# A change to a kernel

A Trainium2 kernel in raw Bass. Each change is traced through the code before it is run; then its result is given, and at the end why.

## The inputs

From the reference program:

~~~python
D_MODEL = 1024
BATCH = 1
SEQ = 256
DEPTH = 1
N_MIXERS = 3
N_LAYERS_A = len(range(0, DEPTH, N_MIXERS))
N_LAYERS_B = len(range(1, DEPTH, N_MIXERS))
N_LAYERS_C = len(range(2, DEPTH, N_MIXERS))
RMS_EPS = 1e-6
N_MOD = 6
FFN_HIDDEN = -(-8 * D_MODEL // (3 * 256)) * 256
NSA_HEAD_DIM = 64
NSA_HEADS = D_MODEL // NSA_HEAD_DIM
NSA_KV_GROUPS = 4
NSA_HEADS_PER_GROUP = NSA_HEADS // NSA_KV_GROUPS
CMP_LEN = 32
CMP_STRIDE = 16
CMP_HIDDEN = 2 * NSA_HEAD_DIM
SEL_LEN = 64
SEL_TOPK = 16
WINDOW = 512
NSA_Q_BLOCK = SEL_LEN
NSA_SCALE = NSA_HEAD_DIM ** -0.5
SEL_BIG = 1e9
NSA_IN = NSA_HEADS * NSA_HEAD_DIM + 6 * NSA_KV_GROUPS * NSA_HEAD_DIM + 3 * NSA_HEADS
RWKV_HEAD_DIM = 64
RWKV_HEADS = D_MODEL // RWKV_HEAD_DIM
DECAY_LORA = 64
AAA_LORA = 64
GATE_LORA = 128
RWKV_GN_EPS = 64e-5
POOL_WINDOWS = (2, 4, 8, 16)
POOL_GROUPS = len(POOL_WINDOWS)
POOL_GROUP_DIM = D_MODEL // POOL_GROUPS
kernel_name = "hybrid_nsa_rwkv7_pool_adaln_trunk"
~~~

The reference program's inputs, by name, type and shape:

~~~text
x: float32 [1, 256, 1024]
c: float32 [1, 1024]
ada_w: float32 [1, 1024, 6144]
ada_b: float32 [1, 6144]
norm_mix_w: float32 [1, 1024]
norm_ffn_w: float32 [1, 1024]
ffn_w_gate: float32 [1, 1024, 2816]
ffn_w_up: float32 [1, 1024, 2816]
ffn_w_down: float32 [1, 2816, 1024]
nsa_w_in: float32 [1, 1024, 2608]
nsa_cmp_pos: float32 [1, 2, 32, 64]
nsa_cmp_w1: float32 [1, 2, 2048, 128]
nsa_cmp_w2: float32 [1, 2, 128, 64]
nsa_qk_norm: float32 [1, 4, 64]
nsa_w_out: float32 [1, 1024, 1024]
rwkv_mu: float32 [0, 6, 1024]
rwkv_w_rkv: float32 [0, 3, 1024, 1024]
rwkv_w0: float32 [0, 1024]
rwkv_wd_a: float32 [0, 1024, 64]
rwkv_wd_b: float32 [0, 64, 1024]
rwkv_a0: float32 [0, 1024]
rwkv_wa_a: float32 [0, 1024, 64]
rwkv_wa_b: float32 [0, 64, 1024]
rwkv_wg_a: float32 [0, 1024, 128]
rwkv_wg_b: float32 [0, 128, 1024]
rwkv_k_k: float32 [0, 1024]
rwkv_k_a: float32 [0, 1024]
rwkv_r_k: float32 [0, 16, 64]
rwkv_ln_w: float32 [0, 1024]
rwkv_ln_b: float32 [0, 1024]
rwkv_w_out: float32 [0, 1024, 1024]
pool_w: float32 [0, 4, 256, 256]
pool_b: float32 [0, 1024]
pool_scale: float32 [0, 1024]
~~~

## The kernel

This version passes the check below. Parts that the changes do not touch are left out, as marked.

~~~python
from contextlib import ExitStack
import concourse.bass as bass
from concourse import mybir
F32 = mybir.dt.float32
F32R = mybir.dt.float32r
ALU = mybir.AluOpType
ACT = mybir.ActivationFunctionType
AX_X = mybir.AxisListType.X
P = 128
MASKED = 1e30
HUGE = 3e38
EPS = 1e-6
# ... lines 13 to 19 left out
def trunk_kernel(nc, x, c, ada_w, ada_b, norm_mix_w, norm_ffn_w, w_gate, w_up, w_down,
                 w_in, cmp_pos, cmp_w1, cmp_w2, qk_norm, w_out, out):
    _, SEQ, D = x.shape
    F = w_gate.shape[2]
    DK = qk_norm.shape[2]
    H = w_out.shape[1] // DK
    G = (w_in.shape[2] - H * DK - 3 * H) // (6 * DK)
    HG = H // G
    L = cmp_pos.shape[2]
    STRIDE = L // 2
    NC = (SEQ - L) // STRIDE + 1
    TT = SEQ // P
    KD = D // P
    NP = G // 2
    QD, KV = H * DK, G * DK
    NB = D // 512
    NJ = F // 256
    SCALE = float(DK) ** -0.5
    assert TT == 2 and KD == 8 and NP == 2 and DK == 64 and HG == 4 and L == 32 and F == NJ * 256
    HALF = 1024
    NRAW, NRING = 3, 6
    START = {"c": 0, "s": 4, "w": 8, "gates": 12, "q0": 14, "q1": 18, "out": 22}
    FFN0 = START["out"] + KD
    COLUMN = {"q0": 0, "q1": NP * HG * DK, "c": QD, "s": QD + 2 * KV, "w": QD + 4 * KV, "gates": QD + 6 * KV}
    NAT = {("s", 0): 0, ("s", 1): 1, ("w", 0): 2, ("w", 1): 3, ("q0", 0): 4, ("q0", 1): 5, ("q1", 0): 6, ("q1", 1): 7}
    ROOT = {use: n for n, use in enumerate(
        ["x", ("s", 0), ("s", 1), ("w", 0), ("w", 1), "kc", ("q0", 0), ("q0", 1), ("q1", 0), ("q1", 1),
# ... lines 47 to 53 left out
    def slot_of(j, what):
        if isinstance(j, int):
            return half_at(j, what) % NRING
        return (FFN0 + 5 + BLOCK.index(what)) % NRING
# ... lines 58 to 71 stand in the diff
        if m == Q1_STEP:
            order += [("q", 1, 0), ("q", 1, 1)]
        if m == NS // 2:
            order += [("cs", 1, 0), ("cs", 1, 1)]
# ... lines 76 to 81 left out
    T_AT = {use: n for n, use in enumerate(order)}
    with ExitStack() as ctx:
        def sem(name):
            return ctx.enter_context(nc.semaphore(name))
# ... lines 86 to 92 left out
        def at(name, shape, offset, dt=F32):
            return nc.alloc_sbuf_tensor_at(name, shape, dt, offset=offset)
        def sb(name, shape, dt=F32):
            offset = here[0]
            here[0] += sized(shape)
            return at(name, shape, offset, dt)
        def region(nbytes):
            offset = here[0]
            here[0] += nbytes
            return offset
# ... lines 103 to 114 left out
        c_rep = sb("c_rep", [P, KD, 32])
        rows = sb("rows", [P, 2, 512])
        ada_bias = sb("ada_bias", [P, 512])
        sums = sb("sums", [P, 12, 8])
# ... lines 119 to 121 left out
        qk_col = sb("qk_col", [P, 4])
# ... lines 123 to 129 left out
        qk_nat = sb("qk_nat", [4, 2, DK])
        pos_nat = sb("pos_nat", [2 * STRIDE, 2, DK])
        gel = sb("gel", [P, 2, 60])
        gel_t = sb("gel_t", [P, 2, 60])
        kcT = sb("kcT", [P, G * NC])
        kc_nat = sb("kc_nat", [G * NC, 2, DK])
        vc = sb("vc", [NC, G, DK])
        cmask = sb("cmask", [P, TT * HG, NC])
        cbias = sb("cbias", [P, NP, 2, TT * HG, NC])
        cprob = sb("cprob", [P, NP, 2 * TT * HG, NC])
        cstat = sb("cstat", [P, 4, 2 * TT * HG])
        cdist = sb("cdist", [P, TT, NC])
        kT = sb("kT", [P, NP, 2, SEQ])
        v_nat = sb("v_nat", [P, TT, 2, KV])
        r_q = region(4096)
        q_nat = at("q_nat", [P, TT, 512], r_q)
        gates_t = at("gates_t", [3 * H, SEQ], r_q)
        gm_b = at("gm_b", [P, D], r_q)
        r_qT = region(8192)
        qT = at("qT", [P, NP, TT, HG, P], r_qT)
        r_bias = region(16384)
        bias = at("bias", [P, H, 2 * P], r_bias)
        gf_b = at("gf_b", [P, D], r_bias)
# ... lines 153 to 164 stand in the diff
        h_f = at("h_f", [P, KD, SEQ], r_p + 8192)
        NLATE = (4, 3)
        ada_l = [[at(f"ada_late{g}_{i}", [P, 4, 256], (r_p, r_h)[g] + 4096 * i) for i in range(NLATE[g])] for g in range(2)]
        r_pt = region(24576)
# ... lines 169 to 174 stand in the diff
        act_hi = at("act_hi", [P, 2, 256], r_pt + 6144, F32R)
        act_lo = at("act_lo", [P, 2, 256], r_pt + 8192, F32R)
        mixed = at("mixed", [P, 2, 512], r_pt + 10240)
        assert here[0] <= nc.sbuf_usable_end, here[0]
        bank = [ctx.enter_context(nc.psum_tensor(f"bank{i}", [P, 512], F32)) for i in range(8)]
# ... lines 180 to 186 stand in the diff
        consts = sem("consts")
        bias_ready = sem("bias_ready")
        dve = sem("dve")
        own = sem("own")
        pool = sem("pool")
        c_tanh, c_ready, sq_x = sem("c_tanh"), sem("c_ready"), sem("sq_x")
        params_t, cols_ready = sem("params_t"), sem("cols_ready")
        x2_ready, x2_squared, xn2_act = sem("x2_ready"), sem("x2_squared"), sem("xn2_act")
        var_ready, root_ready = sem("var_ready"), sem("root_ready")
        xn_ready, xnT, gates_done = sem("xn_ready"), sem("xnT"), sem("gates_done")
        ada_used, rows_ready, mix_cols = sem("ada_used"), sem("rows_ready"), sem("mix_cols")
        hf_ready, hhi_ready, h_ready = sem("hf_ready"), sem("hhi_ready"), sem("h_ready")
        copied, squared, scaled = sem("copied"), sem("squared"), sem("scaled")
        gates_ready = sem("gates_ready")
        t_filled, t_drained = sem("t_filled"), sem("t_drained")
        gel_sq, gel_in, gel_tanh, gel_ready, kc_sum, kc_ready = (sem(n) for n in ("gel_sq", "gel_in", "gel_tanh", "gel_ready", "kc_sum", "kc_ready"))
        s_ready, max_ready, exp_ready, weight_ready, p_ready = (sem(n) for n in ("s_ready", "max_ready", "exp_ready", "weight_ready", "p_ready"))
        cs_ready, ce_ready, cp_ready = sem("cs_ready"), sem("ce_ready"), sem("cp_ready")
        pv_done, ohi_ready, o_ready = sem("pv_done"), sem("ohi_ready"), sem("o_ready")
        late_used = sem("late_used")
        y_done = sem("y_done")
        xn2_ready, xn2T, h2f_ready, h2hi_ready, h2_ready = (sem(n) for n in ("xn2_ready", "xn2T", "h2f_ready", "h2hi_ready", "h2_ready"))
        th_ready, act_ready, ahi_ready, a_ready = (sem(n) for n in ("th_ready", "act_ready", "ahi_ready", "a_ready"))
        y2_done, out_ready, out_done = sem("y2_done"), sem("out_ready"), sem("out_done")
        def unit_of(n):
            return n // 2
        def raw_half(n, width=HALF):
            return raw[:, unit_of(n) % NRAW, (n % 2) * width:(n % 2 + 1) * width]
        def raw_ffn(what):
            slot = (START["out"] + KD) // 2 % NRAW + "GUD".index(what[0])
# ... lines 217 to 227 left out
        def width_of(n):
            return KD // 2 * 3 * H if START["gates"] <= n < START["q0"] else HALF
        block = ctx.enter_context(nc.Block())
        @block.sync
        def _(sp):
            for t in range(TT):
                sp.dma_start(x_sb[:, t, :], x[0, t * P:(t + 1) * P, :]).then_inc(x_in[t], 16)
            ada_v = ada_w[0].rearrange("(p k) n -> p k n", k=KD)
            def load(u, src, cols_of=2 * HALF, shape=None):
                dst = raw[:, u % NRAW, 0:cols_of]
                if shape:
                    dst = dst.rearrange("p (k n) -> p k n", n=shape)
                sp.dma_start(dst, src).then_inc(raw_in[u % NRAW], 16)
            def free(u):
# ... lines 242 to 250 stand in the diff
                free(u)
                if name == "gates":
                    load(u, w_in_v[:, :, COLUMN[name]:COLUMN[name] + 3 * H], KD * 3 * H, 3 * H)
                else:
                    load(u, w_in_v[:, 4 * part:4 * part + 4, COLUMN[name]:COLUMN[name] + 512], shape=512)
            def load_out(part):
# ... lines 257 to 260 left out
                for a in range(2):
                    sp.dma_start(raw[64 * a:64 * a + 64, u % NRAW, :].rearrange("p (i n) -> p i n", i=2),
                                 v[pr, a, :, i:i + 2, :]).then_inc(raw_in[u % NRAW], 8 * 2)
            def load_late(q):
                g, h, k = q // 16, q // 8 % 2, q % 8
                n, slot = q % 16, q % 16 % NLATE[g]
                if n >= NLATE[g]:
                    sp.wait_ge(late_used, q - NLATE[g] + 1)
                elif g == 0:
                    sp.wait_ge(h_ready, 4)
                else:
                    sp.wait_ge(used, START["out"])
                src = ada_v[:, k, 2048 * (g + 1):2048 * (g + 2)].rearrange("p (j n) -> p j n", j=4)[:, :, 256 * h:256 * h + 256]
                sp.dma_start(ada_l[g][slot][:], src).then_inc(late_in[g][slot], 16)
            for part in range(2):
# ... lines 276 to 281 stand in the diff
            for q in range(2):
                load_late(q)
            load_in("s", 1)
            for q in range(2, 5):
# ... lines 286 to 300 left out
            for part in range(2):
                load_in("q1", part)
            for part in range(3):
                load_out(part)
            def load_ffn(j, what):
                if isinstance(j, int) and j == 0:
                    free(FFN0 // 2 + "GUD".index(what))
                else:
                    last = {"G": (j - 1, "G1"), "U": (j - 1, "U1"), "D": (j, "D1")}[what]
                    if isinstance(j, int) and j == 1 and what != "D":
                        sp.wait_ge(lo_done, half_at(0, last[1]) + 1)
                    else:
                        jj, w = last
                        sp.wait_ge(lo_done, FFN0 + 5 + 6 * (jj - 1) + BLOCK.index(w) + 1)
# ... lines 315 to 322 left out
                sp.dma_start(dst, src).then_inc(raw_in[slot], 16)
# ... lines 324 to 335 left out
            for tt in range(TT):
                for nb in range(NB):
                    sp.wait_ge(out_ready, tt * NB + nb + 1)
                    sp.dma_start(out[0, tt * P:(tt + 1) * P, nb * 512:nb * 512 + 512],
                                 out_sb[:, tt, nb * 512:nb * 512 + 512]).then_inc(out_done, 16)
            sp.wait_ge(out_done, 16 * TT * NB)
        @block.gpsimd
        def _(gp):
            g = nc.gpsimd
            n_pool = [0]
            def link(ins):
                n_pool[0] += 1
                ins.then_inc(pool, 1)
                gp.wait_ge(pool, n_pool[0])
# ... lines 350 to 354 left out
            def root(use, n, parts=P):
                k = ROOT[use]
                gp.wait_ge(var_ready, k + 1)
                g.tensor_tensor(roots[0:parts, k, 0:n], sums[0:parts, k, 0:n], minus_half[0:parts, 0:n], ALU.pow).then_inc(root_ready, 1)
# ... lines 359 to 367 left out
            link(g.memset(cmask[:], 1.0))
            g.affine_select(out=cmask[:].rearrange("p (t i) n -> p t i n", t=TT), in_=cmask[:].rearrange("p (t i) n -> p t i n", t=TT),
                            compare_op=ALU.is_ge, fill=0.0, base=1 - L, pattern=[[P, TT], [0, HG], [-STRIDE, NC]], channel_multiplier=1)
            for pr in range(NP):
                v = cbias[:, pr].rearrange("p a (t i) n -> p a t i n", t=TT)
                for a in range(2):
                    last = g.affine_select(out=v[:, a], in_=v[:, a], compare_op=ALU.is_ge, fill=MASKED, base=1 - L,
                                           pattern=[[P, TT], [0, HG], [-STRIDE, NC]], channel_multiplier=1)
            link(last)
            gp.wait_ge(ada_used, KD)
            link(g.iota(bias[:, H - 1, :], pattern=[[-1, 2 * P]], base=P, channel_multiplier=1,
                        allow_small_or_imprecise_dtypes=True))
            for h in range(H):
                last = g.tensor_scalar(bias[:, h, :], bias[:, H - 1, :], slope[h], 0.0, ALU.mult, ALU.add)
            link(last)
# ... lines 383 to 386 left out
            root(("s", 0), G)
            root(("s", 1), G)
            root(("w", 0), G)
            root(("w", 1), G)
            root("kc", 1, G * NC)
            root(("q0", 0), 2 * HG)
            root(("q0", 1), 2 * HG)
            def normalise(m):
                n = P * (STEPS[m][1] + 1)
                gp.wait_ge(weight_ready, m + 1)
                for ab in range(4):
                    last = g.tensor_scalar(prob[:, m % 4, ab, 0:n], prob[:, m % 4, ab, 0:n], weight[:, m % 4, ab:ab + 1], 1.0,
# ... lines 399 to 405 stand in the diff
            root(("x2", 0), 1)
            root(("x2", 1), 1)
        @block.scalar
        def _(act):
            s = nc.scalar
            act.dma_start(cols[:, C_IN, :], c[0].rearrange("(p k) -> p k", k=KD)).then_inc(c_in, 16)
# ... lines 412 to 428 left out
            def hi(n):
                w = width_of(n)
                act.wait_ge(raw_in[unit_of(n) % NRAW], raw_target(n))
                if n >= NRING:
                    act.wait_ge(used, n - NRING + 1)
                s.activation(w_hi[:, n % NRING, 0:w], raw_half(n, w), ACT.Copy).then_inc(hi_done, 1)
# ... lines 435 to 442 left out
                act.wait_ge(used, n - NRING + 1)
                r = slot_of(j, what)
                s.activation(split_parts(w_hi, r, what), raw_ffn(what), ACT.Copy).then_inc(hi_done, 1)
            def ffn_target(slot, o):
# ... lines 447 to 461 stand in the diff
                    act.wait_ge(xnT, i + 1)
                    for k in (2 * i, 2 * i + 1):
                        last = s.activation(h_f[:, k, :], bank[i][:, (k % 2) * 256:(k % 2) * 256 + 256], ACT.Identity,
                                            scale=cols[:, SC_MIX, k:k + 1], bias=cols[:, SH_MIX, k:k + 1])
                    n_own[0] += 1
                    last.then_inc(own, 1)
                    act.wait_ge(own, n_own[0])
# ... lines 469 to 477 stand in the diff
            act.wait_ge(rows_ready, 1)
            load_bias(1)
            act.wait_ge(used, DONE["c"])
            for tt in range(TT):
                s.activation(kcv[:, tt], spread(bank[4 + 2 * tt][:, :].rearrange("p (g d) -> p g d", d=DK), 2, 2), ACT.Copy).then_inc(copied, 1)
            for n in range(7, 12):
                hi(n)
            for tt in range(TT):
                keys("s", tt, tt, 0)
            for n in range(12, 15):
                hi(n)
            act.wait_ge(t_filled, T_AT["hid",] + 1)
            hid = bank[4 + T_AT["hid",] % 2][:, 0:128].rearrange("p (v n) -> p v n", v=2)[:, :, 0:G * NC]
            s.activation(gel_t[:], hid, ACT.Square).then_inc(gel_sq, 1)
            for n in range(15, 16):
                hi(n)
# ... lines 494 to 497 left out
            hi(16)
            act.wait_ge(used, DONE["gates"])
            s.activation(gates_t[:], bank[6][0:3 * H, 0:SEQ], ACT.Tanh, scale=0.5).then_inc(gates_done, 1)
            for n in range(17, 20):
                hi(n)
            act.wait_ge(t_filled, T_AT["cw2",] + 1)
            kcb = bank[4 + T_AT["cw2",] % 2]
            s.activation(kc_nat[:, 0, :], kcb[0:G * NC, 0:DK], ACT.Square, accum_out=sums[0:G * NC, ROOT["kc"], 1:2]).then_inc(kc_sum, 1)
            for n in range(20, 22):
                hi(n)
            for tt in range(TT):
                square("q0", tt, tt, 512)
            act.wait_ge(rows_ready, 2)
# ... lines 511 to 522 left out
                pr, tt = v // TT, v % TT
                act.wait_ge(pv_done, v + 1)
                s.activation(o_hi[:, tt, HG * pr:HG * pr + HG, :], bank[6][:, :].rearrange("p (i n) -> p i n", i=HG),
                             ACT.Copy).then_inc(ohi_ready, 1)
# ... lines 527 to 541 stand in the diff
            for n in (28, 29):
                hi(n)
            for what in FIRST_BLOCK[0:3]:
                hi_ffn(0, what)
            for tt in range(TT):
# ... lines 547 to 549 left out
                for nb in range(NB):
                    act.wait_ge(x2_ready, tt * NB + nb + 1)
                    s.activation(xn[:, tt, nb * 512:nb * 512 + 512], x_sb[:, tt, nb * 512:nb * 512 + 512], ACT.Square,
                                 accum_out=sums[:, ROOT["x2", tt], 4 + nb:5 + nb]).then_inc(x2_squared, 1)
                act.wait_ge(root_ready, ROOT["x2", tt] + 1)
                s.activation(xn[:, tt, 512:1024], x_sb[:, tt, 512:1024], ACT.Copy, scale=roots[:, ROOT["x2", tt], 0:1]).then_inc(xn2_act, 1)
# ... lines 556 to 594 left out
        def _(ve):
            v = nc.vector
            n_dve = [0]
            def link(ins):
                n_dve[0] += 1
                ins.then_inc(dve, 1)
                ve.wait_ge(dve, n_dve[0])
            def mean_eps(use, n, size, parts=P):
                v.tensor_scalar(sums[0:parts, ROOT[use], 0:n], sums[0:parts, ROOT[use], 0:n], 1.0 / size, EPS,
                                ALU.mult, ALU.add).then_inc(var_ready, 1)
# ... lines 605 to 612 left out
            v.tensor_copy(c_rep[:], spread(cols[:, C_ACT, :], 2, 32)).then_inc(c_ready, 1)
            ve.wait_ge(root_ready, ROOT["x"] + 1)
            for t in range(TT):
                v.tensor_scalar(xn[:, t, :], x_sb[:, t, :], roots[:, ROOT["x"], t:t + 1], None, ALU.mult).then_inc(xn_ready, 1)
# ... lines 617 to 631 left out
            def rows_of(gr, bk):
                ve.wait_ge(ada_used, KD) if gr == 0 else ve.wait_ge(late_used, 16 * gr)
                ve.wait_ge(bias_in[gr], 64)
                v.tensor_tensor(rows[:, gr % 2, :], bank[bk][:, :], ada_bias[:], ALU.add).then_inc(rows_ready, 1)
# ... lines 636 to 642 left out
            v.scalar_tensor_tensor(out=as_rows(SC_MIX), in0=columns_in(pb, 2), scalar=1.0, in1=as_rows(W_MIX), op0=ALU.add, op1=ALU.mult).then_inc(cols_ready, 1)
# ... lines 644 to 663 left out
            def t_bank(*use):
                ve.wait_ge(t_filled, T_AT[use] + 1)
                return bank[4 + T_AT[use] % 2]
            def drained(*use, ins):
                ins.then_inc(t_drained, 1)
            def spread_blocks(tt, kv):
                b = t_bank("c", tt, kv)
                for a in range(2):
# ... lines 672 to 674 left out
                    src = b[64 * a:64 * a + 64, :].rearrange("p (g n l) -> p g l n", g=G, l=STRIDE)
                    dst = blocks[64 * a:64 * a + 64, kv].rearrange("p l (g n) -> p g l n", g=G)
                    for g in range(G):
                        last = v.tensor_tensor(dst[:, g, :, at_n:at_n + n], src[:, g, :, first:first + n],
                                               spread(pos_col[64 * a:64 * a + 64, kv, :], 2, n), ALU.add)
                drained("c", tt, kv, ins=last)
# ... lines 681 to 687 stand in the diff
                ve.wait_ge(root_ready, ROOT[name, tt] + 1)
                if name[0] != "q":
                    ve.wait_ge(copied, NAT[name, tt] + 3)
                r = roots[:, ROOT[name, tt], 0:heads]
                if name[0] == "q":
                    v.tensor_tensor(dst.rearrange("p (i a d) -> p a i d", a=2, d=DK), bank[bk][:, :].rearrange("p (a i d) -> p a i d", a=2, d=DK),
                                    spread(r.rearrange("p (a i) -> p a i", a=2), 3, DK), ALU.mult).then_inc(scaled, 1)
                else:
                    v.tensor_tensor(dst.rearrange("p (h d) -> p h d", d=DK), bank[bk][:, 0:heads * DK].rearrange("p (h d) -> p h d", d=DK),
                                    spread(r, 2, DK), ALU.mult).then_inc(scaled, 1)
            for n, (tt, kv) in zip((7, 8, 9, 10), ((0, 0), (0, 1), (1, 0), (1, 1))):
# ... lines 699 to 701 left out
            for tt in range(TT):
                head_sums("s", tt, G)
            lo(12)
            for tt in range(TT):
                head_scale("s", tt, k_nat[:, tt, 0, :], tt, G)
            for n in range(13, 15):
                lo(n)
            b = t_bank("hid")
            hid = b[:, 0:128].rearrange("p (v n) -> p v n", v=2)[:, :, 0:G * NC]
            ve.wait_ge(gel_sq, 1)
            link(v.tensor_scalar(gel_t[:], gel_t[:], GELU_A, 1.0, ALU.mult, ALU.add))
            v.tensor_tensor(gel_t[:], gel_t[:], hid, ALU.mult).then_inc(gel_in, 1)
            lo(15)
            ve.wait_ge(gel_tanh, 1)
            link(v.tensor_scalar(gel_t[:], gel_t[:], 0.5, 0.5, ALU.mult, ALU.add))
            v.tensor_tensor(gel[:], gel_t[:], hid, ALU.mult).then_inc(t_drained, 1)
            for tt in range(TT):
                head_sums("w", tt, G)
            lo(16)
            for tt in range(TT):
                head_scale("w", tt, k_nat[:, tt, 1, :], 2 + tt, G)
            b = t_bank("gates")
            v.tensor_scalar(gates[:], b[:, 0:TT * 3 * H].rearrange("p (t n) -> p t n", t=TT), 0.5, 0.5, ALU.mult, ALU.add).then_inc(t_drained, 1)
            for tt in range(TT):
                b = t_bank("k", tt)
                for br in range(2):
                    last = v.tensor_scalar(kT[:, :, br, tt * P:(tt + 1) * P], b[:, br * 256:br * 256 + 256].rearrange("p (r n) -> p r n", r=NP),
                                           qk_col[:, 2 + br:3 + br], None, ALU.mult)
                last.then_inc(t_drained, 1)
                lo(17 + tt)
            lo(19)
            b = t_bank("cw2")
            ve.wait_ge(kc_sum, 1)
            v.tensor_copy(vc[:], b[0:NC, DK:DK + G * DK].rearrange("p (g d) -> p g d", g=G))
            v.tensor_scalar(sums[0:G * NC, ROOT["kc"], 0:1], sums[0:G * NC, ROOT["kc"], 1:2], 1.0 / DK, EPS,
                            ALU.mult, ALU.add).then_inc(var_ready, 1)
            ve.wait_ge(root_ready, ROOT["kc"] + 1)
# ... lines 739 to 746 stand in the diff
                for tt in range(TT):
                    b = t_bank("q", pr, tt)
                    v.tensor_scalar(qT[:, pr, tt], b[:, :].rearrange("p (i n) -> p i n", i=HG), qk_col[:, 0:1], None, ALU.mult).then_inc(t_drained, 1)
# ... lines 750 to 755 stand in the diff
            ve.wait_ge(bias_ready, 1)
            def c_scores(pr):
                cp = cprob[:, pr]
                for a in range(2):
                    b = t_bank("cs", pr, a)
                    last = v.tensor_tensor(cp[:, a * TT * HG:(a + 1) * TT * HG, :], b[:, 0:TT * HG * NC].rearrange("p (t n) -> p t n", n=NC),
                                           cbias[:, pr, a], ALU.add)
                    last.then_inc(t_drained, 1)
                ve.wait_ge(t_drained, T_AT["cs", pr, 1] + 1)
                link(v.tensor_reduce(cstat[:, 0, :], cp, AX_X, ALU.min))
                v.tensor_tensor(cp, cp, spread(cstat[:, 0, :], 2, NC), ALU.subtract).then_inc(cs_ready, 1)
            def c_weights(pr):
                cp = cprob[:, pr]
                ve.wait_ge(ce_ready, pr + 1)
                for a in range(2):
                    last = v.tensor_tensor(cp[:, a * TT * HG:(a + 1) * TT * HG, :], cp[:, a * TT * HG:(a + 1) * TT * HG, :], cmask[:], ALU.mult)
                link(last)
                link(v.tensor_reduce(cstat[:, 1, :], cp, AX_X, ALU.add))
                link(v.tensor_scalar(cstat[:, 1, :], cstat[:, 1, :], 1e-30, None, ALU.max))
                link(v.reciprocal(cstat[:, 2, :], cstat[:, 1, :]))
                for a in range(2):
                    h0 = (2 * pr + a) * HG
                    last = v.tensor_tensor(cstat[:, 3, a * TT * HG:(a + 1) * TT * HG].rearrange("p (t i) -> p t i", t=TT),
                                           cstat[:, 2, a * TT * HG:(a + 1) * TT * HG].rearrange("p (t i) -> p t i", t=TT),
                                           gates[:, :, h0:h0 + HG], ALU.mult)
                link(last)
                v.tensor_tensor(cp, cp, spread(cstat[:, 3, :], 2, NC), ALU.mult).then_inc(cp_ready, 1)
            def maxima(m):
# ... lines 784 to 788 left out
                for a in range(2):
                    h = (2 * pr + a) * HG + i
                    for br in range(2):
                        v.tensor_tensor_reduce(prob[:, m % 4, 2 * a + br, 0:n], bank[2 * (m % 2) + a][:, br * n:(br + 1) * n],
                                               bias[:, h, 2 * P - n:2 * P], 1.0, HUGE, ALU.add, ALU.min,
                                               negmax[:, m % 4, 2 * a + br:2 * a + br + 1]).then_inc(max_ready, 1)
            def weights(m):
                pr, tt, i = STEPS[m]
                ve.wait_ge(exp_ready, 4 * m + 4)
                link(v.reciprocal(recip[:, m % 4, :], den[:, m % 4, :]))
                gt = gates[:, tt, H:3 * H].rearrange("p (b r a i) -> p r i a b", b=2, r=NP, a=2)[:, pr, i]
                v.tensor_tensor(weight[:, m % 4, :].rearrange("p (a b) -> p a b", a=2), recip[:, m % 4, :].rearrange("p (a b) -> p a b", a=2),
                                gt, ALU.mult).then_inc(weight_ready, 1)
            def take_p(m):
# ... lines 803 to 805 left out
                if tt == 0:
                    b = t_bank("p", m, 0)
                    v.tensor_copy(pt[0][:, :, :, 0, i * P:(i + 1) * P], b[:, :].rearrange("p (a b n) -> p a b n", a=2, b=2)).then_inc(t_drained, 1)
                else:
                    for a in range(2):
                        b = t_bank("p", m, a)
                        v.tensor_copy(pt[1][:, a, :, :, i * P:(i + 1) * P], b[:, :].rearrange("p (b k n) -> p b k n", b=2, k=2)).then_inc(t_drained, 1)
            def take_pc(pr, tt):
                if pr * TT + tt > 0:
                    ve.wait_ge(pv_done, pr * TT + tt)
                for a in range(2):
                    b = t_bank("pc", pr, tt, a)
                    v.tensor_copy(pcT[:, a, :], b[0:NC, :]).then_inc(t_drained, 1)
            def o_rest(n):
                pr, tt = n // TT, n % TT
                ve.wait_ge(ohi_ready, n + 1)
                v.tensor_tensor(o_lo[:, tt, HG * pr:HG * pr + HG, :], bank[6][:, :].rearrange("p (i n) -> p i n", i=HG),
                                o_hi[:, tt, HG * pr:HG * pr + HG, :].bitcast(F32), ALU.subtract).then_inc(o_ready, 1)
# ... lines 824 to 843 stand in the diff
                    lo(ahead[m])
                if m >= LAG:
                    pr, tt, i = STEPS[m - LAG]
                    take_p(m - LAG)
                    if i == HG - 1:
# ... lines 849 to 855 stand in the diff
                lo(n)
            for nb in range(NB):
                b = t_bank("gm", nb)
                v.tensor_copy(gm_b[:, nb * 512:nb * 512 + 512], b[:, :]).then_inc(t_drained, 1)
            v.tensor_copy(as_rows(SH_FFN), columns_in(t_bank("shf"), 2)).then_inc(t_drained, 1)
            v.scalar_tensor_tensor(out=as_rows(SC_FFN), in0=columns_in(t_bank("scf"), 0), scalar=1.0, in1=as_rows(W_FFN),
                                   op0=ALU.add, op1=ALU.mult).then_inc(t_drained, 1)
            for what in FIRST_BLOCK[0:3]:
                lo_ffn(0, what)
            for tt in range(TT):
# ... lines 866 to 869 left out
                for nb in range(NB):
                    link(v.tensor_tensor(mixed[:, nb, :], bank[tt * NB + nb][:, :], gm_b[:, nb * 512:nb * 512 + 512], ALU.mult))
                    v.tensor_tensor(x_sb[:, tt, nb * 512:nb * 512 + 512], x_sb[:, tt, nb * 512:nb * 512 + 512], mixed[:, nb, :],
                                    ALU.add).then_inc(x2_ready, 1)
                k = ROOT["x2", tt]
                ve.wait_ge(x2_squared, NB * (tt + 1))
                link(v.tensor_tensor(sums[:, k, 0:1], sums[:, k, 4:5], sums[:, k, 5:6], ALU.add))
                mean_eps(("x2", tt), 1, D)
                ve.wait_ge(root_ready, k + 1)
                v.tensor_scalar(xn[:, tt, 0:512], x_sb[:, tt, 0:512], roots[:, k, 0:1], None, ALU.mult).then_inc(xn2_ready, 1)
            for tt in range(TT):
                ts = slice(tt * P, (tt + 1) * P)
                ve.wait_ge(xn2T, 2 * tt + 1)
                for k in range(4):
                    last = v.tensor_scalar(h_f[:, k, ts], bank[4 + 2 * tt][:, k * P:(k + 1) * P],
                                           cols[:, SC_FFN, k:k + 1], cols[:, SH_FFN, k:k + 1], ALU.mult, ALU.add)
# ... lines 886 to 890 left out
            def dve_gate(j, f):
                ve.wait_ge(th_ready, 2 * j + f + 1)
                v.scalar_tensor_tensor(out=sg[:, f, :], in0=th[:, f, :], scalar=1.0, in1=bank[4 + f][:, 0:256],
                                       op0=ALU.add, op1=ALU.mult).then_inc(dve, 1)
                ve.wait_ge(dve, n_dve[0] + 2 * j + f + 1)
                v.scalar_tensor_tensor(out=act_f[:, f, :], in0=sg[:, f, :], scalar=0.5, in1=bank[4 + f][:, 256:512],
                                       op0=ALU.mult, op1=ALU.mult).then_inc(act_ready, 1)
# ... lines 898 to 921 left out
            for nb in range(NB):
                b = t_bank("gf", nb)
                v.tensor_copy(gf_b[:, nb * 512:nb * 512 + 512], b[:, :]).then_inc(t_drained, 1)
            ve.wait_ge(t_drained, T_AT["gf", NB - 1] + 1)
            for tt in range(TT):
                ve.wait_ge(y2_done, 1) if tt == 0 else ve.wait_ge(used, half_at(NJ, "D1") + 1)
                for nb in range(NB):
                    link(v.tensor_tensor(mixed[:, nb, :], bank[tt * NB + nb][:, :], gf_b[:, nb * 512:nb * 512 + 512], ALU.mult))
                    v.tensor_tensor(out_sb[:, tt, nb * 512:nb * 512 + 512], x_sb[:, tt, nb * 512:nb * 512 + 512], mixed[:, nb, :],
                                    ALU.add).then_inc(out_ready, 1)
        @block.tensor
        def _(pe):
# ... lines 934 to 947 left out
            for k in range(KD):
                if k == 4:
                    pe.wait_ge(xn_ready, TT)
                    for kk in range(KD):
                        for tt in range(TT):
                            last = t.transpose(bank[kk // 2][:, (kk % 2) * 256 + tt * P:(kk % 2) * 256 + (tt + 1) * P],
# ... lines 954 to 962 stand in the diff
                    last = t.transpose(b[:, q * P:(q + 1) * P], rows[:, gr % 2, q * P:(q + 1) * P], ident[:, :])
                return last
            pe.wait_ge(rows_ready, 1)
            turn_rows(bank[5], 0).then_inc(mix_cols, 1)
            def late(q):
# ... lines 968 to 970 left out
                for j in range(4):
                    last = t.matmul(bank[7][32 * j:32 * j + 32, 256 * h:256 * h + 256], c_rep[:, k, :], ada_l[g][slot][:, j, :],
                                    start=(k == 0), stop=(k == KD - 1))
                last.then_inc(late_used, 1)
            def project(name, bks, hh):
                n = START[name] + hh
                pe.wait_ge(lo_done, n + 1)
                if name == "c":
                    pe.wait_ge(h_ready, hh + 1)
                for kk in range(2):
                    k = 2 * hh + kk
                    w = slice(kk * 512, kk * 512 + 512)
                    for tt in range(TT):
                        last = mm3(bank[bks[tt]][:, :], h_hi[:, k, tt * P:(tt + 1) * P], h_lo[:, k, tt * P:(tt + 1) * P],
                                   w_hi[:, n % NRING, w], w_lo[:, n % NRING, w], k == 0, k == KD - 1)
                last.then_inc(used, 1)
                for q in LATE_BEHIND.get(n, ()):
                    late(q)
            def t_bank(*use):
                n = T_AT[use]
                if n >= 2:
                    pe.wait_ge(t_drained, n - 1)
                return bank[4 + n % 2]
# ... lines 994 to 999 left out
            def hidden(kv):
                if kv == 0:
                    t_bank("hid")
                    pe.wait_ge(cw1_in, 64)
                    pe.wait_ge(t_drained, T_AT["c", 1, 1] + 1)
# ... lines 1005 to 1021 left out
            for hh in range(4):
                project("w", (2, 3), hh)
                if hh in (1, 2):
                    hidden(hh - 1)
            pe.wait_ge(copied, 2)
            for hh in range(2):
                n = START["gates"] + hh
                pe.wait_ge(lo_done, n + 1)
                for kk in range(4):
                    k = 4 * hh + kk
                    w = slice(kk * 3 * H, (kk + 1) * 3 * H)
                    last = mm3(bank[6][0:3 * H, 0:SEQ], w_hi[:, n % NRING, w], w_lo[:, n % NRING, w], h_hi[:, k, :], h_lo[:, k, :],
                               k == 0, k == KD - 1)
# ... lines 1035 to 1037 left out
            for hh in range(4):
                project("q0", (0, 1), hh)
                if hh == 0:
                    pe.wait_ge(gates_done, 1)
                    b = t_bank("gates")
# ... lines 1043 to 1045 left out
                if hh in (1, 2):
                    turn_k(hh - 1)
                if hh == 2:
                    pe.wait_ge(t_drained, T_AT["hid",] + 1)
                    pe.wait_ge(cw2_in, 16)
                    b = t_bank("cw2")
                    t.matmul(b[0:G * NC, 0:DK], gel[:, 0, :], cw2[:, 0, :], start=True, stop=True)
# ... lines 1053 to 1065 stand in the diff
                    pe.wait_ge(scaled, 5 + 2 * pr + tt)
                    for i in range(HG):
                        last = t.transpose(b[:, i * P:(i + 1) * P], q_nat[:, tt, i * P:(i + 1) * P], ident[:, :])
                    last.then_inc(t_filled, 1)
            def c_scores(pr):
                for a in range(2):
                    b = t_bank("cs", pr, a)
                    pe.wait_ge(t_drained, T_AT["q", pr, 1] + 1)
                    for tt in range(TT):
                        for i in range(HG):
                            gc = (2 * pr + a) * NC
                            o = (tt * HG + i) * NC
                            last = t.matmul(b[:, o:o + NC], qT[64 * a:64 * a + 64, pr, tt, i, :], kcT[64 * a:64 * a + 64, gc:gc + NC],
# ... lines 1079 to 1089 left out
            def turn(m):
                pr, tt, i = STEPS[m]
                pe.wait_ge(p_ready, m + 1)
                for bk in range(tt + 1):
                    b = t_bank("p", m, bk)
# ... lines 1095 to 1105 left out
            def values(pr, tt):
# ... lines 1107 to 1111 left out
                pe.wait_ge(t_drained, T_AT["pc", pr, tt, 1] + 1)
# ... lines 1113 to 1121 left out
            def attention_out(ck, tiles):
# ... lines 1123 to 1125 left out
                for tt in tiles:
                    for nb in range(NB):
                        w = slice(nb * 512, nb * 512 + 512)
                        last = mm3(bank[tt * NB + nb][:, :], o_hi[:, tt, ck, :], o_lo[:, tt, ck, :], w_hi[:, n % NRING, w], w_lo[:, n % NRING, w],
                                   ck == 0, ck == KD - 1)
                if 1 in tiles:
                    last.then_inc(used, 1)
                elif ck == KD - 1:
# ... lines 1134 to 1136 left out
            for m in range(NS + LAG):
                if m == Q1_STEP:
# ... lines 1139 to 1145 left out
                    scores(m)
                if m == NS:
                    pe.wait_ge(max_ready, 4 * NS)
                if m >= NS:
# ... lines 1150 to 1156 stand in the diff
                if m >= LAG:
                    pr, tt, i = STEPS[m - LAG]
                    turn(m - LAG)
                    if i == HG - 1:
# ... lines 1161 to 1164 left out
            for nb in range(NB):
                b = t_bank("gm", nb)
                t.matmul(b[:, :], ones[32 * nb:32 * nb + 1, :], rows[32 * nb:32 * nb + 1, 1, :], start=True, stop=True).then_inc(t_filled, 1)
            turn_rows(t_bank("shf"), 1).then_inc(t_filled, 1)
            pe.wait_ge(rows_ready, 3)
            turn_rows(t_bank("scf"), 0).then_inc(t_filled, 1)
            for tt in range(TT):
                for ck in range(HG, KD):
                    attention_out(ck, [tt])
            for i in range(4):
                tt, half = i // 2, i % 2
                pe.wait_ge(xn2_act if half else xn2_ready, tt + 1)
                if i == 0:
                    pe.wait_ge(t_drained, T_AT["scf",] + 1)
# ... lines 1179 to 1181 left out
            def gate_up(j, what):
# ... lines 1183 to 1185 left out
                col = 0 if what[0] == "G" else 256
# ... lines 1187 to 1239 left out
~~~

## The check

Each version is built for the chip and then run in the instruction-level simulator with its race detector on. The run must end, and the outputs must be finite and agree with the reference within bounds. A version can fail by a data race, a semaphore race, a deadlock, NaN or inf, wrong values, a read of memory that it has not written, or a refusal by the build. The simulator fills memory that was never written with NaN and refuses most reads of bytes that still belong to an earlier tile. The race detector takes semaphore waits and drains, with what follows from them, as order. Queue order serves between TensorE's matmuls and transposes, except in the row-tile case below; on another engine it does not order a compute instruction's write after an earlier compute instruction's read, whatever the distance. It also counts as data races, when nothing orders them, two engines on one PSUM bank and 32-partition quadrant, reads included; two matmuls from different row tiles of one tiling mode into one bank and quadrant; and two Pool instructions in which different Q7 cores both read or both write the same 16 partitions, the cores being counted from each operand's start partition. A wait on an engine's compute instruction covers its earlier compute instructions. Most reads of SBUF or PSUM bytes last written under another tensor's name are refused, padding included.

## Change 1, to the kernel above

~~~diff
--- before.py
+++ after.py
@@ -58,14 +58,14 @@
     STEPS = [(pr, tt, i) for pr in range(NP) for tt in range(TT) for i in range(HG)]
     NS = len(STEPS)
     LAG = 3
-    Q1_STEP = 6
+    Q1_STEP = 7
     Q1_AT = {0: 2, 1: 3}
     LATE_BEHIND = {}
     for n, q in zip(range(START["s"], START["gates"]), ((0,), (1, 2), (3,), (4, 5), (6,), (7, 8), (9,), (10,))):
         LATE_BEHIND[n] = q
     for n, q in zip(range(START["q0"], START["q1"]), ((11, 12), (13,), (14,), (15,))):
         LATE_BEHIND[n] = q
-    LATE_STEP = {m: (16 + 2 * (m - 5), 17 + 2 * (m - 5)) for m in range(5, 13)}
+    LATE_STEP = {m: range(16 + 2 * (m - 7), 18 + 2 * (m - 7)) for m in range(7, 15)}
     order = [("c", tt, kv) for tt in range(TT) for kv in range(2)]
     order += [("hid",), ("gates",), ("k", 0), ("k", 1), ("cw2",), ("kc",), ("q", 0, 0), ("q", 0, 1), ("cs", 0, 0), ("cs", 0, 1)]
     for m in range(NS + LAG):
@@ -153,12 +153,10 @@
         r_o = region(16384)
         o_hi = at("o_hi", [P, TT, KD, P], r_o, F32R)
         o_lo = at("o_lo", [P, TT, KD, P], r_o + 8192, F32R)
-        sq = at("sq", [P, 512], r_o)
+        sq = at("sq", [P, 2, 512], r_o)
         kcv = at("kcv", [P, TT, 2 * G, 2, DK], r_o + 8192)
-        k_nat = at("k_nat", [P, TT, 2, KV], r_o + 2048)
+        k_nat = at("k_nat", [P, TT, 2, KV], r_o + 4096)
         out_sb = at("out_sb", [P, TT, D], r_o + 8192)
-        ada_e = [at("ada_e0", [P, 4, 512], r_bias), at("ada_e1", [P, 4, 512], r_bias + 8192),
-                 at("ada_e2", [P, 4, 512], r_o)]
         r_p = region(16384)
         prob = at("prob", [P, 4, 4, 2 * P], r_p)
         xn = at("xn", [P, TT, D], r_p)
@@ -169,6 +167,8 @@
         cw1 = at("cw1", [P, 2, STRIDE, P], r_pt)
         blocks = at("blocks", [P, 2, STRIDE, G * NC], r_pt + 16384)
         pt = [at("pt0", [P, 2, 2, 1, HG * P], r_pt + 16384), at("pt1", [P, 2, 2, 2, HG * P], r_pt)]
+        ada_e = [at(f"ada_e{k}", [P, 4, 512], offset) for k, offset in enumerate(
+            [r_bias, r_bias + 8192, r_o, r_o + 8192, r_qT, r_pt, r_pt + 8192, r_pt + 16384])]
         th = at("th", [P, 2, 256], r_pt)
         sg = at("sg", [P, 2, 256], r_pt + 2048)
         act_f = at("act_f", [P, 2, 256], r_pt + 4096)
@@ -180,7 +180,7 @@
         x_in = [sem(f"x_in{t}") for t in range(TT)]
         c_in, norm_in, qk_in, pos_in, cw2_in, cw1_in = (sem(n) for n in ("c_in", "norm_in", "qk_in", "pos_in", "cw2_in", "cw1_in"))
         bias_in = [sem(f"bias_in{g}") for g in range(3)]
-        ada_in = [sem(f"ada_in{i}") for i in range(3)]
+        ada_in = [sem(f"ada_in{k}") for k in range(KD)]
         late_in = [[sem(f"late_in{g}_{i}") for i in range(NLATE[g])] for g in range(2)]
         raw_in = [sem(f"raw_in{i}") for i in range(NRAW)]
         hi_done, lo_done, used = sem("hi_done"), sem("lo_done"), sem("used")
@@ -242,9 +242,7 @@
                 if u >= NRAW:
                     sp.wait_ge(lo_done, 2 * (u - NRAW) + 2)
             for k in range(KD):
-                if k >= 3:
-                    sp.wait_ge(ada_used, k - 2)
-                sp.dma_start(ada_e[k % 3][:], ada_v[:, k, 0:2048].rearrange("p (j n) -> p j n", j=4)).then_inc(ada_in[k % 3], 16)
+                sp.dma_start(ada_e[k][:], ada_v[:, k, 0:2048].rearrange("p (j n) -> p j n", j=4)).then_inc(ada_in[k], 16)
             w_in_v = w_in[0].rearrange("(k p) n -> p k n", p=P)
             def load_in(name, part):
                 u = START[name] // 2 + part
@@ -276,6 +274,7 @@
                 load_in("c", part)
             load_in("s", 0)
             w1_v = cmp_w1[0].rearrange("v (a l d) f -> v a d l f", a=2, l=STRIDE)
+            sp.wait_ge(ada_used, KD)
             for kv in range(2):
                 for a in range(2):
                     sp.dma_start(cw1[64 * a:64 * a + 64, kv, :, :], w1_v[kv, a]).then_inc(cw1_in, 16)
@@ -399,7 +398,7 @@
                                            ALU.mult, ALU.mult)
                 last.then_inc(p_ready, 1)
             for m in range(NS):
-                if m == 4:
+                if m == 5:
                     root(("q1", 0), 2 * HG)
                     root(("q1", 1), 2 * HG)
                 normalise(m)
@@ -447,15 +446,16 @@
                 before = 16 * sum(2 if START["out"] // 2 <= v < FFN0 // 2 else 1 for v in range(slot, FFN0 // 2, NRAW))
                 return before + 16 * (o + 1)
             DONE = {name: START[name] + (2 if name == "gates" else 4) for name in START}
-            PREV = dict(zip(list(NAT)[1:], list(NAT)))
+            PREV = dict(zip(list(NAT)[2:], list(NAT)))
             def square(name, tt, bk, width):
                 act.wait_ge(used, DONE[name])
-                if NAT[name, tt] >= 1:
+                if (name, tt) in PREV:
                     act.wait_ge(var_ready, ROOT[PREV[name, tt]] + 1)
-                s.activation(sq[:, 0:width], bank[bk][:, 0:width], ACT.Square).then_inc(squared, 1)
+                s.activation(sq[:, NAT[name, tt] % 2, 0:width], bank[bk][:, 0:width], ACT.Square).then_inc(squared, 1)
             def keys(name, tt, bk, br):
                 square(name, tt, bk, KV)
                 s.activation(v_nat[:, tt, br, :], bank[bk][:, KV:2 * KV], ACT.Copy).then_inc(copied, 1)
+            hi(0)
             for i in range(4):
                 if i % 2:
                     act.wait_ge(cols_ready, 1)
@@ -469,9 +469,7 @@
                 else:
                     act.wait_ge(hf_ready, i // 2 + 1)
                 s.activation(h_hi[:, 2 * i:2 * i + 2, :], h_f[:, 2 * i:2 * i + 2, :], ACT.Copy).then_inc(hhi_ready, 1)
-                if i == 0:
-                    hi(0)
-                if i == 2:
+                if i == 1:
                     hi(1)
             for n in range(2, 7):
                 hi(n)
@@ -527,15 +525,15 @@
             c_exp(0)
             ahead = {0: 22, 1: 23, 2: 24, 4: 25, 5: 26, 6: 27}
             for m in range(NS + LAG):
-                if m == 4:
-                    for tt in range(TT):
-                        square("q1", tt, 6 + tt, 512)
                 if m == NS // 2:
                     c_exp(1)
                 if m < NS:
                     exps(m)
                 if m in ahead:
                     hi(ahead[m])
+                if m == 4:
+                    for tt in range(TT):
+                        square("q1", tt, 6 + tt, 512)
                 if m > LAG and (m - LAG) % HG == 0:
                     o_part((m - LAG) // HG - 1)
             o_part(NP * TT - 1)
@@ -681,7 +679,7 @@
             def head_sums(name, tt, heads):
                 k = NAT[name, tt]
                 ve.wait_ge(squared, k + 1)
-                link(v.tensor_reduce(sums[:, ROOT[name, tt], 0:heads], sq[:, 0:heads * DK].rearrange("p (h d) -> p h d", d=DK), AX_X, ALU.add))
+                link(v.tensor_reduce(sums[:, ROOT[name, tt], 0:heads], sq[:, k % 2, 0:heads * DK].rearrange("p (h d) -> p h d", d=DK), AX_X, ALU.add))
                 v.tensor_scalar(sums[:, ROOT[name, tt], 0:heads], sums[:, ROOT[name, tt], 0:heads], 1.0 / DK, EPS,
                                 ALU.mult, ALU.add).then_inc(var_ready, 1)
             def head_scale(name, tt, dst, bk, heads):
@@ -739,8 +737,6 @@
             for a in range(2):
                 last = v.tensor_scalar(kc_nat[:, a, :], b[0:G * NC, 0:DK], roots[0:G * NC, ROOT["kc"], 0:1], None, ALU.mult)
             last.then_inc(t_drained, 1)
-            b = t_bank("kc")
-            v.tensor_scalar(kcT[:], b[:, 0:G * NC], qk_col[:, 1:2], None, ALU.mult).then_inc(t_drained, 1)
             lo(20)
             rows_of(1, 7)
             def queries(pr):
@@ -750,6 +746,8 @@
             for tt in range(TT):
                 head_sums("q0", tt, 2 * HG)
             lo(21)
+            b = t_bank("kc")
+            v.tensor_scalar(kcT[:], b[:, 0:G * NC], qk_col[:, 1:2], None, ALU.mult).then_inc(t_drained, 1)
             for tt in range(TT):
                 head_scale("q0", tt, q_nat[:, tt, :], tt, 2 * HG)
             queries(0)
@@ -824,20 +822,20 @@
             c_scores(0)
             ahead = {0: 22, 1: 23, 2: 24, 4: 25, 5: 26, 6: 27}
             for m in range(NS + LAG):
-                if m == 5:
-                    for tt in range(TT):
-                        head_scale("q1", tt, q_nat[:, tt, :], 6 + tt, 2 * HG)
                 if m == Q1_STEP:
                     queries(1)
                 if m == NS // 2:
                     c_scores(1)
                 if m < NS:
                     maxima(m)
+                if m == Q1_STEP - 1:
+                    for tt in range(TT):
+                        head_scale("q1", tt, q_nat[:, tt, :], 6 + tt, 2 * HG)
                 if m in (0, NS // 2):
                     c_weights(0 if m == 0 else 1)
                 if 1 <= m <= NS:
                     weights(m - 1)
-                if m == 4:
+                if m == 5:
                     for tt in range(TT):
                         head_sums("q1", tt, 2 * HG)
                 if m in ahead:
@@ -849,7 +847,7 @@
                         take_pc(pr, tt)
                 if m > LAG and (m - LAG) % HG == 0:
                     o_rest((m - LAG) // HG - 1)
-                if m == 14:
+                if m == 15:
                     rows_of(2, 7)
             o_rest(NP * TT - 1)
             for n in (28, 29):
@@ -954,9 +952,9 @@
                                                xn[:, tt, kk * P:(kk + 1) * P], ident[:, :])
                         if kk % 2:
                             last.then_inc(xnT, 1)
-                pe.wait_ge(ada_in[k % 3], 16 * (k // 3 + 1))
+                pe.wait_ge(ada_in[k], 16)
                 for j in range(4):
-                    last = t.matmul(bank[4][32 * j:32 * j + 32, :], c_rep[:, k, :], ada_e[k % 3][:, j, :], start=(k == 0), stop=(k == KD - 1))
+                    last = t.matmul(bank[4][32 * j:32 * j + 32, :], c_rep[:, k, :], ada_e[k][:, j, :], start=(k == 0), stop=(k == KD - 1))
                 last.then_inc(ada_used, 1)
             def turn_rows(b, gr):
                 for q in range(4):
@@ -1053,13 +1051,13 @@
                     for g in range(G):
                         last = t.matmul(b[0:NC, DK + g * DK:DK + (g + 1) * DK], gel[:, 1, g * NC:(g + 1) * NC], cw2[:, 1, :], start=True, stop=True)
                     last.then_inc(t_filled, 1)
-                if hh == 3:
+            pe.wait_ge(rows_ready, 2)
+            for hh in range(2):
+                project("q1", (6, 7), hh)
+                if hh == 0:
                     pe.wait_ge(t_drained, T_AT["cw2",] + 1)
                     b = t_bank("kc")
                     t.transpose(b[:, 0:G * NC], kc_nat[:].rearrange("p a d -> p (a d)"), ident[0:G * NC, 0:G * NC]).then_inc(t_filled, 1)
-            pe.wait_ge(rows_ready, 2)
-            for hh in range(2):
-                project("q1", (6, 7), hh)
             def queries(pr):
                 for tt in range(TT):
                     b = t_bank("q", pr, tt)
@@ -1150,7 +1148,7 @@
                     attention_out(m - NS, range(TT))
                 if m in Q1_AT:
                     project("q1", (6, 7), Q1_AT[m])
-                if m == 5:
+                if m == Q1_STEP:
                     pe.wait_ge(scaled, 8)
                 for q in LATE_STEP.get(m, ()):
                     late(q)
~~~

### Trace

1. Hunks, in order.
- Q1_STEP 6→7, LATE_STEP 5..12 → 7..14 (q 16..31, bank 7). This also moves the ("q",1,·) entries in T_AT.
- `sq` doubles to two slots and `k_nat` moves to r_o+4096.
- `ada_e` grows from three buffers to eight, over r_bias, r_o, r_qT and r_pt, with eight `ada_in` semaphores. The SP loads lose their ring wait.
- SP waits `ada_used` KD before cw1.
- gp's q1 roots move from m=4 to m=5.
- ACT: PREV distance is 2, `square` is slotted, hi(0) and hi(1) come earlier, and the q1 squares follow exps(4) and hi(25).
- DVE: slotted head_sums, kcT after lo(21), q1 head_scale at m=6 after maxima, q1 head_sums at m=5, rows_of(2,7) at m=15.
- PE: one `ada_in` per k, kc transpose behind q1 hh=0, scaled wait at m=7.

2. Layout. `sq` is 2·512·4 = 4096 bytes at r_o. `k_nat` is 2·2·256·4 = 4096 at r_o+4096, ending at r_o+8192, where `kcv` begins. Each `ada_e` is 4·512·4 = 8192 bytes. r_bias and r_o hold two each, r_qT one, r_pt three (24576). All fit, none overlap, and no region grows.

3. Who next writes under the ada buffers?
- Bias: gp has `gp.wait_ge(ada_used, KD)` before the iota.
- cw1 over e5 and e6: the new `sp.wait_ge(ada_used, KD)` stands before these DMAs.
- blocks over e7: DVE writes after `t_bank("c",...)`, whose t_filled comes from PE after the ada matmuls.
- sq over e2 and kcv over e3: ACT waits `used` DONE["s"] or DONE["c"], later PE work.
- qT over e4: behind t_filled for q.
- PE reads each buffer after `ada_in[k]` ≥ 16, with one DMA per semaphore, so no partial count can mislead.
- The output target of the early x squares (sq_x) is in left-out lines and cannot be checked.

4. Does the new SP wait close a cycle? Before it come x, the eight ada loads, c (units 0, 1) and s part 0 (unit 2). All are below NRAW, so `free` does not wait. PE's ada loop needs xn and c_rep, from x and ACT's own DMA of c. hi(0) and hi(1) need only unit 0. Nothing in the chain needs cw1.

5. ACT hi order: hi(0) before the loop, hi(1) at i=1, then 2..6. hi_done still counts 0, 1, 2. Moving them earlier removes no producer that DVE needs, since hi(1) needs neither hf_ready nor DVE.

6. PREV. NAT order is s0,s1,w0,w1,q00,q01,q10,q11, so PREV maps k to k-2, and slots are k%2. w0 (slot 0) waits var_ready ROOT[s0]+1 = 2. That increment follows a linked reduce that read slot 0. q1,0 (k=6) waits for q0,0, at 7. q1,1 waits for q0,1, at 8. s0 and s1 have no predecessor. DVE reads `sq[:, k % 2]` after squared k+1. With the old wait gone, could two engines share a bank? head_scale s0 reads bank 0 only after copied 3, while ACT may be on bank 1. w0 waits for copied 5. For q0, squared precedes the root, so each bank is handed over.

7. kc move. T_AT keeps cw2=8, kc=9, then q. PE fills kc after q1 hh=0, before queries(0). DVE drains it after q0 head_sums and lo(21), before queries(0). Possible cycle:
- PE before kc needs rows_ready 2, which DVE gives after late_used 16 (late(15) behind n=17).
- It needs lo_done 19, given by lo(18), and cw2 drained.
- DVE before kc needs squared 5 and 6 (used 18), and hi 21 (used 16, raw unit 10 behind lo_done 16).
- All of these are earlier. kcT is read by c_scores(0), which waits `t_drained` for ("q",0,1), later than kc on DVE.

8. The q1 chain.
- PE m=0,1 finishes used 22.
- ACT m=4: exps(4) needs DVE maxima(4). hi(25) needs used 20 and unit 12, freed at lo_done 20. Then the squares.
- DVE m=5: weights(4), then head_sums q1 (squared 8).
- gp: normalise(4) needs weight_ready 5, given just before; then the roots at m=5.
- DVE m=6: maxima(6) needs scores(6); head_scale waits root_ready 10; weights(5) follows, which gp's normalise(5) wants only after its roots.
- PE m=7: queries(1) needs scaled 7 and 8.
- No cycle. c_scores(1) at m=8 waits for the ("q",1,1) drain from DVE m=7, before pr=1's first scores at step 8. `queries(1)` heads its step in the printed DVE and order code. PE's matching body is mostly left out.

9. Does values(0,0) on bank 6 race with head_scale q1 tt=0? PE waited scaled 8 at m=5; now that comes at m=7, while m=6 has m-LAG=3, i=3, so bank 6 is reused before it. On DVE, m=6 issues head_scale (banks 6 and 7) before take_p(3) and take_pc(0,0). `values` holds `pe.wait_ge(t_drained, T_AT["pc", pr, tt, 1] + 1)`, met by take_pc's last copy, which covers DVE's earlier reads. ACT's square of bank 6 is covered through squared. Lines 1107-1111, before that wait, are not printed. If a PV matmul stood there, that wait would not order the pair; likely none does. The printed wait orders what follows it.

10. Bank 7. late(16) at m=7 follows `pe.wait_ge(scaled, 8)`, which stands before the late loop in the same iteration. Steps 7..14 give 16,17 … 30,31, sixteen in all. rows_of(2,7) at DVE m=15 waits late_used 32, and PE m=14 needs nothing from DVE's end of m=15. SP's late loads wait late_used q-2; units 11..13 were queued before them, enough for hi through 27. A load of unit 17 (needs lo(29), after the loop) ahead of late(31) would have hung the old order too.

11. o_hi over sq. o_part(0) at ACT m=7 writes r_o..r_o+2048, slot 0. It waits pv_done 1, from PE after take_pc(0,0) on DVE m=6, after the m=5 reduce was linked. o_part(1) writes r_o+4096..6144, old k_nat, which PE turned long before. pr=1 pieces over slot 1 come later still.

12. q_nat at DVE m=6 overwrites q0 data, whose PE transposes were seen through t_filled in queries(0). The eight ada buffers add five semaphores; the names printed total far below the 256 the Trainium skill's overview gives.

13. Weighing. No printed line gives a fault. The riskiest new access is PE's bank 6 write at m=6 beside the q1 head_scale, closed by values' wait on the pc drain. Left-out lines 1107-1111 and the sq_x target carry the remaining doubt. The forecast is a pass.

Verdict before the run: it passes the check (chance of passing: 83 in 100).

### Result

The version passed the check.

## Why change 1 passed

A near version deadlocked:

~~~text
DeadlockException: Deadlock detected!
simulate(): machine quiescent with 28 timeline(s) still parked — deadlock:
  core 0 I-1402: parked on SemWait { wait: SyncWait { sync_type: semaphore, id: 129, ant_name: Some("hi_done"), wait_mode: sem_ge_imm, wait_value: Some(26), wait_reg: None }, receive_overhead_ns: 7 }
  core 0 I-213: parked on SemWait { wait: SyncWait { sync_type: semaphore, id: 179, ant_name: Some("late_used"), wait_mode: sem_ge_imm, wait_value: Some(17), wait_reg: None }, receive_overhead_ns: 0 }
[cut]
~~~

From that version to this one:

~~~diff
--- before.py
+++ after.py
@@ -154,7 +154,7 @@
         o_hi = at("o_hi", [P, TT, KD, P], r_o, F32R)
         o_lo = at("o_lo", [P, TT, KD, P], r_o + 8192, F32R)
-        sq = at("sq", [P, 512], r_o)
+        sq = at("sq", [P, 2, 512], r_o)
         kcv = at("kcv", [P, TT, 2 * G, 2, DK], r_o + 8192)
-        k_nat = at("k_nat", [P, TT, 2, KV], r_o + 2048)
+        k_nat = at("k_nat", [P, TT, 2, KV], r_o + 4096)
         out_sb = at("out_sb", [P, TT, D], r_o + 8192)
         r_p = region(16384)
@@ -447,10 +447,10 @@
                 return before + 16 * (o + 1)
             DONE = {name: START[name] + (2 if name == "gates" else 4) for name in START}
-            PREV = dict(zip(list(NAT)[1:], list(NAT)))
+            PREV = dict(zip(list(NAT)[2:], list(NAT)))
             def square(name, tt, bk, width):
                 act.wait_ge(used, DONE[name])
-                if NAT[name, tt] >= 1:
+                if (name, tt) in PREV:
                     act.wait_ge(var_ready, ROOT[PREV[name, tt]] + 1)
-                s.activation(sq[:, 0:width], bank[bk][:, 0:width], ACT.Square).then_inc(squared, 1)
+                s.activation(sq[:, NAT[name, tt] % 2, 0:width], bank[bk][:, 0:width], ACT.Square).then_inc(squared, 1)
             def keys(name, tt, bk, br):
                 square(name, tt, bk, KV)
@@ -530,9 +530,9 @@
                 if m < NS:
                     exps(m)
+                if m in ahead:
+                    hi(ahead[m])
                 if m == 4:
                     for tt in range(TT):
                         square("q1", tt, 6 + tt, 512)
-                if m in ahead:
-                    hi(ahead[m])
                 if m > LAG and (m - LAG) % HG == 0:
                     o_part((m - LAG) // HG - 1)
@@ -680,5 +680,5 @@
                 k = NAT[name, tt]
                 ve.wait_ge(squared, k + 1)
-                link(v.tensor_reduce(sums[:, ROOT[name, tt], 0:heads], sq[:, 0:heads * DK].rearrange("p (h d) -> p h d", d=DK), AX_X, ALU.add))
+                link(v.tensor_reduce(sums[:, ROOT[name, tt], 0:heads], sq[:, k % 2, 0:heads * DK].rearrange("p (h d) -> p h d", d=DK), AX_X, ALU.add))
                 v.tensor_scalar(sums[:, ROOT[name, tt], 0:heads], sums[:, ROOT[name, tt], 0:heads], 1.0 / DK, EPS,
                                 ALU.mult, ALU.add).then_inc(var_ready, 1)
~~~

The delicate place is step m=4. On DVE, `lo(ahead[m])` is `lo(25)` and comes before the q1 `head_sums`, which now run at m=5.

In the near version, ACT issued both q1 squares before `hi(25)`. With one `sq` buffer, `square("q1", 1)` waited for the `var_ready` of q1 tile 0. DVE gives that only at m=5, after `lo(25)`, and `lo(25)` needs hi(25). The message shows `hi_done` parked at 26, which is hi(25)'s count. It names no engine for that wait, so DVE's `lo(25)` is the likely holder. `late_used` at 17 fits SP's load of q=19 (19-3+1), a later victim.

The passing version cuts the cycle twice:
- `list(NAT)[2:]` makes the second square wait only for q0 tile 1, `var_ready` 8. The two `sq` slots make that safe.
- `hi(ahead[m])` now precedes the squares.

By the printed code either cut alone would do; neither was run alone. The original kernel kept the distance of one safely because its DVE ran `head_sums("q1", ...)` at m=4, before `if m in ahead`.

The rule comes from the code's in-order waits and the message: a wait must not stand ahead, on its own queue, of the instruction that its producer needs.

The trace in hindsight. Steps 6 and 8 decided it. Step 6 derives `var_ready` 7 and 8 for the q1 squares, and step 8 puts hi(25) before them and the sums at DVE m=5. Step 8 never sets DVE's `lo(25)` at m=4 against hi(25), the edge that closed the near cycle, so its "No cycle" is right but thinly shown.



Step 9 guessed at the lines before the wait in `values`, step 8 at PE's `queries(1)` body, step 10 at where the late loads stand among the unit loads, and step 3 left the sq_x target open. The pass settles those doubts for the simulator, not for the chip.

To carry over. When work is moved one loop step later on one engine, list what that engine waits for in between, and check that the other engine issues each of those producers before any wait on the moved work.
